# A change to a kernel

A Trainium2 kernel in Tile for eight cores. Each change is traced through the code before it is run; then its result is given, and at the end why.

## The inputs

From the reference program:

~~~python
D_MODEL = 1024
BATCH = 1
SEQ = 512
DEPTH = 1
N_HEADS = 16
HEAD_DIM = 64
N_KV = 4
HPG = N_HEADS // N_KV
ATTN_DIM = N_HEADS * HEAD_DIM
KV_DIM = N_KV * HEAD_DIM
CMP_BLOCK = 32
CMP_STRIDE = 16
CMP_HIDDEN = 256
SEL_BLOCK = 64
N_SEL = 16
WINDOW = 512
Q_BLOCK = 128
FORCE_BONUS = 1e4
LRU_WIDTH = 1024
LRU_BLOCKS = 16
LRU_BW = LRU_WIDTH // LRU_BLOCKS
CONV_W = 4
LRU_C = 8.0
D_FF = -(-8 * D_MODEL // 768) * 256
IN_DIM = ATTN_DIM + 6 * KV_DIM + 3 * N_HEADS + 2 * LRU_WIDTH + 2 * D_MODEL
EPS = 1e-6
kernel_name = "hybrid_nsa_rglru_gated_block"
~~~

The reference program's inputs, by name, type and shape, before any split over the cores:

~~~text
x: bfloat16 [1, 512, 1024]
norm1_g: bfloat16 [1, 1024]
w_in: bfloat16 [1, 1024, 6704]
q_norm_g: bfloat16 [1, 64]
k_norm_g: bfloat16 [1, 3, 64]
cmp_pos_k: bfloat16 [1, 32, 64]
cmp_w1_k: bfloat16 [1, 32, 64, 256]
cmp_b1_k: bfloat16 [1, 256]
cmp_w2_k: bfloat16 [1, 256, 64]
cmp_b2_k: bfloat16 [1, 64]
cmp_pos_v: bfloat16 [1, 32, 64]
cmp_w1_v: bfloat16 [1, 32, 64, 256]
cmp_b1_v: bfloat16 [1, 256]
cmp_w2_v: bfloat16 [1, 256, 64]
cmp_b2_v: bfloat16 [1, 64]
conv_w: bfloat16 [1, 4, 1, 1024]
conv_b: bfloat16 [1, 1024]
lru_wa: bfloat16 [1, 16, 64, 64]
lru_ba: bfloat16 [1, 1024]
lru_wi: bfloat16 [1, 16, 64, 64]
lru_bi: bfloat16 [1, 1024]
lru_lambda: bfloat16 [1, 1024]
w_o_attn: bfloat16 [1, 1024, 1024]
w_o_lru: bfloat16 [1, 1024, 1024]
w_out: bfloat16 [1, 1024, 1024]
norm2_g: bfloat16 [1, 1024]
w_gate: bfloat16 [1, 1024, 2816]
w_up: bfloat16 [1, 1024, 2816]
w_down: bfloat16 [1, 2816, 1024]
~~~

## The kernel

This version passes the check below. Parts that the changes do not touch are left out, as marked.

~~~python
import numpy as np
import ml_dtypes
import concourse.bass as bass
from concourse import mybir
C8 = ("core_a", "core_b", "hbm")
A = mybir.ActivationFunctionType
ALU = mybir.AluOpType
BF = mybir.dt.bfloat16
F16 = mybir.dt.float16
F32 = mybir.dt.float32
EPS = 1e-6
NH = 2
TH = 512 // NH
QT = TH // 128
# ... lines 15 to 31 left out
def _tables():
    p = np.arange(128)
    ident = np.eye(128, dtype=np.float32)
    bones = np.zeros((128, 128), np.float32)
    bones[:64, :64] = 1.0 / 64
    bones[64:, 64:] = 1.0 / 64
    cend = np.arange(31) * 16 + 31
    cb = np.concatenate([ident, bones], 1).astype(ml_dtypes.bfloat16)
    kk = np.arange(-384, 128)
    krel = np.where(kk[None, :] <= p[:, None], kk[None, :], -1e32).astype(np.float32)
    tq = np.arange(4)[None, :, None] * 128 + p[:, None, None]
    crel = np.where(cend[None, None, :] <= tq, cend[None, None, :], -1e32).astype(np.float32)
    tt = np.zeros((128, 32), np.float32)
    tt[:31, :31] = np.eye(31)
    tt[31, :31] = 1.0
    cf = np.concatenate([krel, crel.reshape(128, 124), tt], 1).astype(np.float32)
    sl = np.power(2.0, -8.0 * np.arange(1, 17) / 16).astype(np.float32)
    per = np.zeros((8, 128, 2), np.float32)
    for c in range(8):
        per[c] = -sl[2 * c:2 * c + 2]
# ... lines 52 to 69 stand in the diff
        self.cc = cc
        self.sems = list(cc.sems)
    def __call__(self, ev, src, pattern, how="repeat"):
        s = self.sems.pop(0)
        n = self.cc.remote_dma_broadcast_einops(ev, src, remote_sem=s, **{how: pattern})
        self.cc.wait_inc(s, n, acquire=[ev])
def kernel(tc, ins, outs):
    nc = tc.nc
    cb_np, cf_np, per_np = _tables()
    cb_d = nc.inline_tensor(cb_np, name="tab_cb")
    cf_d = nc.inline_tensor(cf_np, name="tab_cf")
    per_d = nc.inline_tensor(per_np, name="tab_per")
    V, S, P, T, D = nc.vector, nc.scalar, nc.gpsimd, nc.tensor, nc.sync
    with tc.sbuf_pool(name="w", bufs=1) as wp, tc.sbuf_pool(name="t", bufs=2) as tp, \
            tc.psum_pool(name="ps", bufs=1) as pp:
        def W(shape, dt, name):
            return wp.tile(shape, dt, name=name)
        ev_l = W([128, 8, 512], BF, "ev_l")
        ev = {"l": ev_l}
        for h in range(NH):
            ev["a", h] = W([128, 8, TH], BF, f"ev_a{h}")
            ev["m", h] = W([128, 8, TH], BF, f"ev_m{h}")
            ev["x", h] = W([128, 8, TH], BF, f"ev_x{h}")
            ev["s", h] = W([128, 8, QT], F32, f"ev_s{h}")
            for f in range(3):
                ev["g", h, f] = W([128, 8, TH], BF, f"ev_g{h}{f}")
            for u in range(QT):
                ev["o", h, u] = W([128, 8, 128], BF, f"ev_o{h}{u}")
        with tc.collective(replica_groups=[list(range(8))], shared_outs=[e[:] for e in ev.values()],
                           sems=len(ev)) as cc:
            _body(tc, ins, outs, W, tp, pp, ev, _Exchange(cc), cb_d, cf_d, per_d)
def _body(tc, ins, outs, W, tp, pp, ev, xchg, cb_d, cf_d, per_d):
    nc = tc.nc
    V, S, P, T, D = nc.vector, nc.scalar, nc.gpsimd, nc.tensor, nc.sync
    def tmp(shape, dt, name, bufs=2, tag=None):
        return tp.tile(shape, dt, name=name, tag=tag or name, bufs=bufs)
    def k1(shape, dt, name):
        return tmp(shape, dt, name, 10, "k1")
    def big(shape, dt, name):
        return tmp(shape, dt, name, 3, "big")
    def wt(name):
        return tmp([128, 8, 128], BF, name, 7, "wt")
    def mm(shape=(128, 512), dt=F32):
        return pp.tile(list(shape), dt, name="mm", tag="mm", bufs=6)
    def after(inst, other):
        tc.add_manual_dep(inst.ins, other.ins.name, mybir.DependencyInfo(
            mybir.DependencyClass.Sync, mybir.DependencyReason.DATA), reason="group activation tables")
    pid = D.partition_id()
    grp = pid // 2
    def small(name, shape, src, dt=BF):
        t = W(shape, dt, name)
        D.dma_start(out=t[:], in_=src)
        return t
    def col1(src):
        return src.rearrange("(p o) -> p o", o=1)
    def wcols(name, c0):
        t = wt(name)
        D.dma_start(out=t[:], in_=win[:, :, bass.ds(pid * 128 + c0, 128)])
        return t
    def kvpair(t, j0, j1):
        for a, j in enumerate((j0, j1)):
            D.dma_start(out=t[:, :, 64 * a:64 * a + 64], in_=win[:, :, bass.ds(grp * 64 + 1024 + 256 * j, 64)])
    def wload(t, src):
        D.dma_start(out=t[:], in_=src)
        return t
    win = ins["w_in"][0].rearrange("(k p) n -> p k n", p=128)
    x_sb = big([128, 4, 1024], BF, "x_sb")
    xin = ins["x"][0].rearrange("(i p) d -> p i d", p=128)
    D.dma_start(out=x_sb[:, 0], in_=xin[:, 0])
    cb = W([128, 256], BF, "cb")
    D.dma_start(out=cb[:], in_=cb_d[:])
    ident, bones = cb[:, 0:128], cb[:, 128:256]
    for i in range(1, 4):
        D.dma_start(out=x_sb[:, i], in_=xin[:, i])
    g1 = small("g1", [128, 8], ins["norm1_g"][0].rearrange("(k p) -> p k", p=128))
    wq = wcols("wq", 0)
    gq = W([128, 1], BF, "gq")
    for h in range(2):
        D.dma_start(out=gq[64 * h:64 * h + 64], in_=col1(ins["q_norm_g"][0]))
    gk = small("gk", [128, 1], ins["k_norm_g"][0, 1:3].rearrange("a (p o) -> (a p) o", o=1))
    wkk = wt("wkk")
    kvpair(wkk, 2, 4)
    lam = small("lam", [128, 1], col1(ins["lru_lambda"][0]))
    wl = wcols("wl", 2608)
    cw = small("cw", [128, 4], ins["conv_w"][0, :, 0, :].rearrange("i p -> p i"))
# ... lines 155 to 162 stand in the diff
    ba = small("ba", [128, 1], col1(ins["lru_ba"][0]))
    bi = small("bi", [128, 1], col1(ins["lru_bi"][0]))
    per = small("per", [128, 2], per_d[bass.ds(pid, 1)].rearrange("a p n -> (a p) n"), F32)
    cf = small("cf", [128, 668], cf_d[:], F32)
    krel, crel, tt = cf[:, 0:512], cf[:, 512:636], cf[:, 636:668]
    wg_l = wcols("wg_l", 3632)
# ... lines 169 to 179 stand in the diff
            D.dma_start(out=w2[n][:, :, 64 * h:64 * h + 64],
                        in_=ins["cmp_w2_" + n][0].rearrange("(h p) d -> p h d", p=128))
    wm = [wcols("wm0", 4656)]
    wm.append(wcols("wm1", 5680))
    wol = wload(wt("wol"), ins["w_o_lru"][0].rearrange("(k p) n -> p k n", p=128))
    gc = W([128, 1], BF, "gc")
    b2k = W([128, 1], BF, "b2k")
    for h in range(2):
        r = slice(64 * h, 64 * h + 64)
        D.dma_start(out=gc[r], in_=col1(ins["k_norm_g"][0, 0]))
        D.dma_start(out=b2k[r], in_=col1(ins["cmp_b2_k"][0]))
    b2v = small("b2v", [1, 64], ins["cmp_b2_v"][:, :])
    woa = wload(wt("woa"), ins["w_o_attn"][0].rearrange("(k p) n -> p k n", p=128))
    xo = small("xo", [128, 4, 128], xin[:, :, bass.ds(pid * 128, 128)])
    g2 = small("g2", [128, 1], col1(ins["norm2_g"][0]))
    wout = wload(wt("wout"), ins["w_out"][0].rearrange("(k p) n -> p k n", p=128))
    wga = wload(big([128, 8, 352], BF, "wga"), ins["w_gate"][0].rearrange("(k p) n -> p k n", p=128))
    wup = wload(big([128, 8, 352], BF, "wup"), ins["w_up"][0].rearrange("(k p) n -> p k n", p=128))
    wdn = big([128, 8, 3, 128], BF, "wdn")
    wds = ins["w_down"][0].rearrange("(r q) n -> q r n", q=352)
    for f, (f0, fn) in enumerate(((0, 128), (128, 128), (256, 96))):
        D.dma_start(out=wdn[0:fn, :, f], in_=wds[f0:f0 + fn])
    hT = W([128, 8, 512], F16, "hT")
    wai = W([128, 2, 128], BF, "wai")
    P.memset(wai[:], 0.0)
    epst = W([128, 1], F32, "epst")
    V.memset(epst[:], EPS)
    mhalf = W([128, QT], F32, "mhalf")
    V.memset(mhalf[:], -0.5)
    ones = W([128, 128], BF, "ones")
    V.memset(ones[:], 1.0)
    onesf = W([128, 128], F32, "onesf")
    P.memset(onesf[:], 1.0)
    zw = W([128, 512], BF, "zw")
    V.memset(zw[:], 0.0)
    pw = mm()
    for _ in range(14):
        T.matmul(pw[:], zw[:, 0:128], zw[:], start=True, stop=True)
    S.preload_act_table_set("natural_log_exp_and_others")
    ssa = W([128, 4], F32, "ssa")
    ssb = W([128, 4], F32, "ssb")
# ... lines 221 to 256 stand in the diff
            last = T.matmul(p[:], w[:, k], hT[:, k], start=k == 0, stop=k == 7)
        return p
    gqs = W([128, 1], F32, "gqs")
    P.tensor_scalar(gqs[:], gq[:], -0.125, None, op0=ALU.mult)
    sp = W([128, 6], F32, "sp")
    P.tensor_scalar(sp[:, 0:1], lam[:], -1.0, 0.0, op0=ALU.mult, op1=ALU.max)
    cbf = W([128, 1], F32, "cbf")
    P.tensor_copy(cbf[:], cbias[:])
    hb = W([128, 2], F32, "hb")
    P.tensor_scalar(hb[:, 0:1], ba[:], 0.5, None, op0=ALU.mult)
    P.tensor_scalar(hb[:, 1:2], bi[:], 0.5, None, op0=ALU.mult)
    for a, raw in enumerate((war, wir)):
        for b in range(2):
            r = slice(64 * b, 64 * b + 64)
            P.tensor_copy(wai[r, a, r], raw[r])
    dgc = k1([128, 4, 128], BF, "dgc")
    for i in range(4):
        P.tensor_scalar(dgc[:, i], ident, cw[:, i:i + 1], None, op0=ALU.mult)
    S.activation(sp[:, 1:2], lam[:], A.Abs)
    S.activation(sp[:, 1:2], sp[:, 1:2], A.Exp, scale=-1.0)
    S.activation(sp[:, 1:2], sp[:, 1:2], A.Ln, bias=1.0)
    P.tensor_tensor(sp[:, 2:3], sp[:, 0:1], sp[:, 1:2], op=ALU.add)
    P.tensor_scalar(sp[:, 3:4], sp[:, 2:3], 4.0, None, op0=ALU.mult)
    P.tensor_scalar(sp[:, 4:5], sp[:, 2:3], -4.0, None, op0=ALU.mult)
    xbp = W([128, 516], BF, "xbp")
    P.memset(xbp[:, 0:4], 0.0)
    kb2 = [W([128, 512], F32, "kb2"), krel]
    cb2 = W([128, 2, 4, 31], F32, "cb2")
    for h in range(2):
# ... lines 286 to 292 stand in the diff
        sq = tmp([128, 512], BF, "sq", 3)
        S.activation(sq[:, :n], p[:, :n], A.Square)
        return sq
    def hn_mean(sq, n=512):
        pm = mm()
        T.matmul(pm[:, :n], bones, sq[:, :n], start=True, stop=True)
        return pm
    def hn_rsqrt(pm, n=512):
        rr = tmp([128, 512], F32, "rr")
        S.activation(rr[:, :n], pm[:, :n], A.Ln, bias=epst[:])
        S.activation(rr[:, :n], rr[:, :n], A.Exp, scale=-0.5)
        return rr
    def hn_scale(p, rr, gain, out, n=512):
        V.scalar_tensor_tensor(out, p[:, :n], gain, rr[:, :n], op0=ALU.mult, op1=ALU.mult)
    vt = W([128, 4, 128], BF, "vt")
    gts = W([128, 4, 6], F32, "gts")
    def values(i2):
        pv = mm([128, 2, 134])
        for i in range(2):
            for k in range(8):
                ti = 2 * i2 + i
                T.matmul(pv[:, i], hT[:, k, 128 * ti:128 * ti + 128], wv[:, k], start=k == 0, stop=k == 7)
        return pv
    def values_out(i2, pv):
        V.tensor_copy(vt[:, 2 * i2:2 * i2 + 2], pv[:, :, 0:128])
        V.tensor_scalar(gts[:, 2 * i2:2 * i2 + 2], pv[:, :, 128:134], -80.0, None, op0=ALU.max)
    hx = W([128, 2, 2, 31], F32, "hx")
    hu = W([128, 2, 2, 31], F32, "hu")
    hid = W([128, 2, 2, 31], BF, "hid")
    kb = [W([128, 16, 32], BF, "kb" + n) for n in "kv"]
    b1f = [W([128, 2], F32, "b1f" + n) for n in "kv"]
    def blocks(pc, a, l, eng):
        src = pc[64 * a:64 * a + 64]
        dst = kb[a][64 * l:64 * l + 64, :, 0:31].rearrange("p j n -> p n j")
        eng(dst[:, :, 0:8], src[:, 0:496].rearrange("p (n j l) -> p l n j", j=8, l=2)[:, l])
        eng(dst[:, :, 8:16], src[:, 16:512].rearrange("p (n j l) -> p l n j", j=8, l=2)[:, l])
    def positions():
        pq = mm([128, 2, 16], BF)
        for a, n in enumerate("kv"):
            T.transpose(pq[:, a], pos[n][:], ident[0:16, 0:16])
        return pq
# ... lines 334 to 356 stand in the diff
        V.tensor_tensor(hu[:], hu[:], hx[:], op=ALU.mult)
        V.tensor_scalar(hu[:], hu[:], -27.0, None, op0=ALU.max)
    def gelu_act():
        S.activation(hu[:], hu[:], A.Exp, scale=-1.5957691216057308)
        S.activation(hu[:], hu[:], A.Ln, bias=1.0)
        S.activation(hu[:], hu[:], A.Exp, scale=-1.0)
    def gelu_out():
        V.tensor_tensor(hid[:], hx[:], hu[:], op=ALU.mult)
    kcb = W([128, 32], F32, "kcb")
    kcT = W([128, 32], F16, "kcT")
    vc = W([32, 64], BF, "vc")
    def compressed_k():
        pkc = mm([128, 32])
        for f in range(2):
            T.matmul(pkc[:, 0:31], w2["k"][:, f], hid[:, 0, f], start=f == 0, stop=f == 1)
        return pkc
    def compressed_v():
        pvc = mm([32, 64])
        for f in range(2):
            T.matmul(pvc[0:31], hid[:, 1, f], w2["v"][:, f, 0:64], start=f == 0, stop=False)
        T.matmul(pvc[0:31], ones[0:1, 0:31], b2v[:], start=False, stop=True)
        return pvc
    po = [pp.tile([128, TH], F32, name=f"po{h}", tag=f"po{h}", bufs=1) for h in range(NH)]
    attT = [W([128, TH], BF, f"attT{h}") for h in range(NH)]
    class Item:
        def __init__(self, i, h):
            self.i, self.h, self.n = i, h, 128 * (i + 1)
            self.hf, u = divmod(i, QT)
            self.hr = slice(64 * h, 64 * h + 64)
            self.us = slice(128 * u, 128 * u + 128)
        def scores(self):
            i, n = self.i, self.n
            self.pS = [mm() for _ in range(2)]
            for b in range(2):
                T.matmul(self.pS[b][:, 0:n], qT[self.hr, 128 * i:128 * i + 128], kT[b][self.h][self.hr, 0:n],
                         start=True, stop=True)
        def rowmax(self):
            n = self.n
            self.nm = tmp([128, 2], F32, "nm", 9)
            self.sb = [tmp([128, 512], F32, "sb", 6) for _ in range(2)]
            for b in range(2):
                V.tensor_tensor_reduce(out=self.sb[b][:, 0:n], in0=self.pS[b][:, 0:n], in1=kb2[self.h][:, 512 - n:512],
                                       scale=1.0, scalar=3e38, op0=ALU.add, op1=ALU.min,
# ... lines 400 to 448 left out
    def cmp_rowmax(pscs):
        for h in range(2):
            V.tensor_tensor(sbc[:, h], pscs[h][:, :, 0:31], cb2[:, h], op=ALU.add)
        V.tensor_reduce(nmc[:], sbc[:], axis=mybir.AxisListType.X, op=ALU.min)
        V.tensor_scalar(nmc[:], nmc[:], 1e20, None, op0=ALU.min)
        V.tensor_tensor(sbc[:], sbc[:], wide(nmc), op=ALU.subtract)
    def cmp_exp():
        S.activation(sbc[:], sbc[:], A.Exp, scale=-1.0)
    def cmp_weights():
        V.tensor_reduce(smc[:], sbc[:], axis=mybir.AxisListType.X, op=ALU.add)
        V.tensor_scalar(smc[:], smc[:], 1e-30, None, op0=ALU.max)
        V.reciprocal(smc[:], smc[:])
        for h in range(2):
            V.tensor_tensor(smc[:, h], smc[:, h], gts[:, :, 3 * h:3 * h + 1].rearrange("p i o -> p (i o)"),
                            op=ALU.mult)
        V.tensor_tensor(pbc[:], sbc[:], wide(smc), op=ALU.mult)
    def cmp_trans():
        pct = mm([32, 2, 512], BF)
        for h in range(2):
            for i in range(4):
                T.transpose(pct[0:31, h, 128 * i:128 * i + 128], pbc[:, h, i], ident)
        return pct
    def att_end(hf):
        for h in range(2):
            hr = slice(64 * h, 64 * h + 64)
            T.matmul(po[hf][hr], vc[0:31], ptc[0:31, h, hf * TH:hf * TH + TH], start=False, stop=True)
    def att_out(hf):
        V.tensor_copy(attT[hf][:], po[hf][:])
        xchg(ev["a", hf][:], attT[hf][:], "R p f -> S p R f")
    it = [Item(i, h) for i in range(4) for h in range(2)]
    qT = W([128, 512], F16, "qT")
    kk = W([128, 512], F16, "kk")
    ksw = W([128, 512], F16, "ksw")
    kT = [[kk, ksw], [ksw, kk]]
    xc = W([128, 512], BF, "xc")
    gg = W([128, 512], BF, "gg")
    th = [W([128, 512], F32, f"th{a}") for a in range(2)]
    z = W([128, 512], F32, "z")
    av = W([128, 512], F32, "av")
# ... lines 488 to 494 stand in the diff
    elem = {"DVE": V, "POOL": P}
    cp = {"DVE": V.tensor_copy, "ACT": S.copy}
    def step(f):
        steps[f.__name__] = f
        return f
    def keep(name, f):
        def run(e):
            v[name] = f()
        steps[name] = run
    keep("pq", lambda: proj(wq))
    keep("pk", lambda: proj(wkk))
    keep("px", lambda: proj(wl))
    keep("pc", lambda: proj(wkc))
# ... lines 508 to 514 stand in the diff
        keep("rr" + n, lambda n=n: hn_rsqrt(v["rm" + n]))
    @step
    def qT_(e):
        hn_scale(v["pq"], v["rrq"], gqs[:], qT[:])
    @step
    def kk_(e):
        hn_scale(v["pk"], v["rrk"], gk[:], kk[:])
    @step
    def ksw_(e):
        V.tensor_copy(ksw[64:128], kk[0:64])
        V.tensor_copy(ksw[0:64], kk[64:128])
    @step
    def T1(e):
        S.preload_act_table_set("gelu_apprx_tanh_and_others")
    @step
    def T2(e):
        S.preload_act_table_set("natural_log_exp_and_others")
    @step
    def T3(e):
        S.preload_act_table_set("silu_and_others")
    @step
    def xbp_(e):
        cp[e](xbp[:, 4:516], v["px"][:])
    for a in range(2):
        for l in range(2):
            steps[f"bl{a}{l}"] = lambda e, a=a, l=l: blocks(v["pc"], a, l, cp[e])
    @step
    def conv(e):
        v["conv"] = mm()
        for i in range(4):
            T.matmul(v["conv"][:], dgc[:, i], xbp[:, 1 + i:513 + i], start=i == 0, stop=i == 3)
    @step
    def xc_(e):
        if e == "DVE":
            V.tensor_scalar(xc[:], v["conv"][:], cbias[:], None, op0=ALU.add)
        else:
            S.activation(xc[:], v["conv"][:], A.Identity, bias=cbf[:])
    @step
    def gg_(e):
        S.activation(gg[:], v["pg"][:], A.Gelu_apprx_tanh)
    def gate_proj(a):
        p = mm()
        T.matmul(p[:], wai[:, a], xc[:], start=True, stop=True)
        return p
    for a in "01":
        keep("pr" + a, lambda a=int(a): gate_proj(a))
        steps["th" + a] = lambda e, a=a: S.activation(th[int(a)][:], v["pr" + a][:], A.Tanh, scale=0.5,
                                                      bias=hb[:, int(a):int(a) + 1])
    @step
    def z_(e):
        S.activation(z[:], th[0][:], A.Tanh, scale=sp[:, 3:4], bias=sp[:, 3:4])
    @step
    def t1a(e):
        P.tensor_tensor(t1[:], th[1][:], xc[:], op=ALU.mult)
# ... lines 569 to 576 stand in the diff
    @step
    def av_(e):
        S.activation(av[:], th[0][:], A.Exp, scale=sp[:, 4:5], bias=sp[:, 4:5])
    @step
    def om1(e):
        S.activation(om[:], av[:], A.Square)
    @step
    def om2(e):
        V.scalar_tensor_tensor(om[:], om[:], 1.0, z[:], op0=ALU.add, op1=ALU.mult)
        V.tensor_scalar(om[:], om[:], 1e-18, None, op0=ALU.max)
    @step
    def om3(e):
        S.activation(om[:], om[:], A.Ln, scale=0.25)
        S.activation(om[:], om[:], A.Exp, scale=0.5)
    @step
    def scan(e):
        V.tensor_tensor_scan(hsc[:], av[:], t1[:], 0.0, ALU.mult, ALU.add)
    @step
    def lru_o_(e):
        elem[e].tensor_tensor(lru_o[:], hsc[:], gg[:], op=ALU.mult)
        xchg(ev["l"][:], lru_o[:], "R p f -> S p R f")
    keep("pos", positions)
# ... lines 599 to 607 stand in the diff
    steps["gact"] = lambda e: gelu_act()
    steps["gout"] = lambda e: gelu_out()
    keep("pkc", compressed_k)
    keep("pvc", compressed_v)
    steps["kcb"] = lambda e: V.tensor_scalar(kcb[:, 0:31], v["pkc"][:, 0:31], b2k[:], None, op0=ALU.add)
    keep("csq", lambda: hn_square(kcb, 31))
    keep("crm", lambda: hn_mean(v["csq"], 31))
    keep("crr", lambda: hn_rsqrt(v["crm"], 31))
    steps["kcT"] = lambda e: hn_scale(kcb, v["crr"], gc[:], kcT[:, 0:31], 31)
    steps["vc"] = lambda e: V.tensor_copy(vc[0:31], v["pvc"][0:31])
    keep("csc", cmp_scores)
    steps["crow"] = lambda e: cmp_rowmax(v["csc"])
    steps["cexp"] = lambda e: cmp_exp()
    steps["cw"] = lambda e: cmp_weights()
    keep("ctr", cmp_trans)
    for h in range(2):
        steps[f"ptc{h}"] = lambda e, h=h: cp[e](ptc[0:31, h], v["ctr"][0:31, h])
    @step
    def gte(e):
        S.activation(gts[:], gts[:], A.Exp, scale=-1.0)
    @step
    def gtr(e):
        V.tensor_scalar(gts[:], gts[:], 1.0, None, op0=ALU.add)
        V.reciprocal(gts[:], gts[:])
    @step
    def open_(e):
        for h in range(NH):
            T.matmul(po[h][:], zw[:, 0:128], zw[:, 0:TH], start=True, stop=False)
    for n, one in enumerate(it):
        steps[f"sc{n}"] = lambda e, o=one: o.scores()
        steps[f"rw{n}"] = lambda e, o=one: o.rowmax()
        steps[f"ex{n}"] = lambda e, o=one: o.exps()
        steps[f"we{n}"] = lambda e, o=one: o.weights()
        for b, c in enumerate("ab"):
            steps[f"dg{c}{n}"] = lambda e, o=one, b=b: o.diag(b, elem[e])
            steps[f"e{c}{n}"] = lambda e, o=one, b=b: o.evict(b, cp[e])
        steps[f"tr{n}"] = lambda e, o=one: o.trans()
        steps[f"va{n}"] = lambda e, o=one: o.values()
# ... lines 646 to 658 stand in the diff
        for i in range(4):
            T.transpose(p[:, 128 * i:128 * i + 128], xo[:, i], ident)
        return p
    keep("xo", own_x)
# ... lines 663 to 673 stand in the diff
            T.matmul(p[:], zw[:, 0:128], zw[:], start=True, stop=True)
    def half(hf):
        return slice(hf * TH, hf * TH + TH)
    ml = [W([128, TH], F32, f"ml{h}") for h in range(NH)]
# ... lines 678 to 814 stand in the diff
~~~

## The check

Each version is built for the chip and then run in the instruction-level simulator with its race detector on. The run must end, and the outputs must be finite and agree with the reference within bounds. A version can fail by a data race, a semaphore race, a deadlock, NaN or inf, wrong values, a read of memory that it has not written, or a refusal by the build. The simulator fills memory that was never written with NaN and refuses most reads of bytes that still belong to an earlier tile. Tile gives a tile its slot at its first write; tiles of one tag take their slots in the order in which the code first writes them, while other ready work may be reordered; a deadlock over slots is found when the kernel is built.

## Change 1, to the kernel above

~~~diff
--- before.py
+++ after.py
@@ -52,18 +52,23 @@
     return cb, cf, per
 ORDER = """
     pq/PE pk/PE sqq/ACT rmq/PE sqk/ACT px/PE rrq/ACT qT/DVE rmk/PE xbp/DVE pos/PE rrk/ACT pc/PE posc/DVE T1/ACT
-    kk/DVE conv/PE bl10/DVE bl00/ACT bl01/DVE pg/PE xc/ACT ksw/DVE bl11/DVE pr0/PE gg/ACT sc3/PE sc7/PE th0/ACT
-    rw3/DVE pr1/PE z/ACT rw7/DVE val0/PE th1/ACT val1/PE vt0/DVE T2/ACT t1a/POOL sc1/PE vt1/DVE sc6/PE t1b/POOL
-    av/ACT rw1/DVE hid1/PE gte/ACT om1/ACT gtr/DVE ex1/ACT om2/DVE ex3/ACT hid0/PE we1/DVE hs1/DVE dgb1/POOL
-    om3/ACT we3/DVE dga1/POOL rw6/DVE dga3/POOL ex7/ACT t1c/POOL ht1/PE pm1/PE hs0/DVE hb1/DVE dgb3/DVE ex6/ACT
-    scan/DVE we7/DVE ht0/PE tr3/PE mgr1/ACT hb0/DVE dgb7/POOL tr1/PE we6/DVE open/PE ea1/ACT sc0/PE eb3/ACT
-    gin/DVE dgb6/POOL ea3/ACT eb1/ACT dga6/POOL va3/PE va1/PE lru_o/DVE tr6/PE gact/ACT dga7/DVE sc2/PE rw0/DVE
-    ea6/ACT gout/DVE tr7/PE rw2/DVE eb6/ACT pkc/PE ex0/ACT kcb/DVE va6/PE ea7/DVE pvc/PE csq/ACT sc4/PE eb7/ACT
-    vc/DVE we0/DVE crm/PE rw4/DVE crr/ACT dgb0/POOL xo/PE va7/PE ex2/ACT dga0/POOL sc5/PE kcT/DVE tr0/PE rw5/DVE
-    csc/PE eb0/ACT ex4/ACT we2/DVE pm0/PE crow/DVE dgb2/POOL ex5/ACT dga2/POOL we4/DVE xoT/DVE cexp/ACT we5/DVE
-    dga4/POOL ea0/ACT mgr0/ACT cw/DVE va0/PE dga5/POOL tr2/PE eb2/ACT dgb4/POOL T3/ACT dgb5/POOL tr4/PE ea2/DVE
-    ctr/PE eb4/DVE tr5/PE ptc1/ACT ptc0/DVE va2/PE ea5/DVE ea4/ACT ae0/PE eb5/ACT aT0/DVE va4/PE mg/ACT va5/PE
-    ae1/PE aT1/DVE
+    kk/DVE conv/PE bl10/DVE bl01/ACT ksw/DVE pg/PE bl00/DVE xc/ACT bl11/ACT pr0/PE gg/ACT sc5/PE th0/ACT pr1/PE
+    rw5/DVE sc6/PE th1/ACT hid0/PE rw6/DVE z/ACT t1a/POOL T2/ACT sc7/PE hb0/DVE hid1/PE t1b/POOL rw7/DVE ex5/ACT
+    val1/PE hb1/DVE gin/DVE ex6/ACT val0/PE vt1/DVE sc4/PE vt0/DVE gact/ACT pm0/PE rw4/DVE gte/ACT av/ACT gtr/DVE
+    ex4/ACT gout/DVE we6/DVE we5/DVE pvc/PE dga6/POOL pkc/PE vc/DVE pm1/PE kcb/DVE dgb6/POOL mgc0/DVE om1/ACT
+    dga5/POOL csq/ACT we4/DVE ex7/ACT dgb5/POOL om2/DVE dgb4/POOL crm/PE tr5/PE mgc1/DVE crr/ACT xo/PE ea5/ACT
+    open/PE we7/DVE tr6/PE om3/ACT kcT/DVE xoT/DVE dga7/POOL csc/PE dgb7/POOL dga4/DVE crow/DVE ea6/ACT t1c/POOL
+    eb5/ACT mgs1/ACT W3/PE tr7/PE scan/DVE va5/PE eb6/DVE cexp/ACT lru_o/POOL ea7/ACT cw/DVE W5/PE tr4/PE eb7/ACT
+    sc2/PE eb4/ACT va6/PE mgs0/ACT va7/PE ea4/DVE ctr/PE rw2/DVE va4/PE ptc1/DVE sc1/PE ptc0/DVE ex2/ACT sc3/PE
+    sc0/PE rw1/DVE ae1/PE aT1/DVE ex1/ACT rw0/DVE W2/PE pl1/PE we2/DVE rw3/DVE ex0/ACT dga2/POOL dgb2/POOL we1/DVE
+    pl0/PE ex3/ACT ml1/DVE dgb1/POOL dga1/DVE we0/DVE pa1/PE ml0/DVE dga0/POOL T3/ACT we3/DVE dgb0/POOL dga3/DVE
+    tr1/PE dgb3/POOL ma1/DVE tr2/PE ea1/DVE tr0/PE eb1/ACT mb1/DVE ea2/ACT tr3/PE ea0/DVE eb2/ACT va1/PE ea3/DVE
+    eb3/ACT va2/PE eb0/DVE va3/PE va0/PE ae0/PE aT0/DVE W3/PE px1/PE mine1/DVE x21/DVE W2/PE pa0/PE xh1/DVE
+    sqx1/ACT pss1/PE ms1/DVE ma0/DVE mb0/DVE W3/PE gu12/PE rs1/DVE pw1/POOL dr1/DVE spr1/PE px0/PE rb1/ACT
+    gr12/DVE ur12/DVE sg12/ACT gu10/PE x20/DVE mine0/DVE sqx0/ACT xh0/DVE at12/DVE pss0/PE gu11/PE ms0/DVE
+    gr10/DVE ur10/DVE sg10/ACT rs0/DVE at10/DVE pw0/POOL gu00/PE gr11/DVE ur11/DVE sg11/ACT dr0/DVE at11/DVE
+    spr0/PE gu01/PE rb0/ACT ur00/DVE gr00/DVE sg00/ACT at00/DVE gu02/PE gr01/DVE ur01/DVE sg01/ACT at01/DVE
+    dn10/PE gr02/DVE ur02/DVE sg02/ACT at02/DVE dn11/PE fo10/DVE fo11/DVE dn01/PE dn00/PE fo01/DVE fo00/DVE
 """
 class _Exchange:
     def __init__(self, cc):
@@ -155,8 +160,9 @@
     cbias = small("cbias", [128, 1], col1(ins["conv_b"][0]))
     wkc = wt("wkc")
     kvpair(wkc, 0, 1)
-    pos = {}
+    pos, b1 = {}, {}
     for n in "kv":
+        b1[n] = small("b1" + n, [128, 2], ins["cmp_b1_" + n][0].rearrange("(h p) -> p h", p=128))
         pos[n] = small("pos" + n, [16, 128], ins["cmp_pos_" + n][0].rearrange("(j l) d -> j (l d)", l=2))
     war = small("war", [128, 64], ins["lru_wa"][0].rearrange("b k j -> (b k) j"))
     wir = small("wir", [128, 64], ins["lru_wi"][0].rearrange("b k j -> (b k) j"))
@@ -169,11 +175,10 @@
     wv = W([128, 8, 134], BF, "wv")
     kvpair(wv, 3, 5)
     D.dma_start(out=wv[:, :, 128:134], in_=win[:, :, bass.ds(pid * 6 + 2560, 6)])
-    w1, w2, b1 = {}, {}, {}
+    w1, w2 = {}, {}
     for n in "kv":
         w1[n] = big([128, 16, 256], BF, "w1" + n)
         D.dma_start(out=w1[n][:], in_=ins["cmp_w1_" + n][0].rearrange("(j l) d f -> (l d) j f", l=2))
-        b1[n] = small("b1" + n, [128, 2], ins["cmp_b1_" + n][0].rearrange("(h p) -> p h", p=128))
     for n in "kv":
         w2[n] = W([128, 2, 128], BF, "w2" + n)
         for h in range(2 if n == "k" else 1):
@@ -221,36 +226,58 @@
     r1 = W([128, 4], F32, "r1")
     dgr = k1([128, 4, 128], F16, "dgr")
     g1f = W([128, 8], F32, "g1f")
-    for i in range(4):
+    tot = W([128, 4], F32, "tot")
+    P.tensor_copy(g1f[:], g1[:])
+    M = mybir.EngineType
+    start = tc.manual_schedule(engines={M.PE, M.Activation, M.DVE})
+    start.__enter__()
+    def square(i):
         ja = tmp([128, 512], BF, "ja", 3, "sq")
         S.activation(ja[:], x_sb[:, i, 0:512], A.Square, accum_out=ssa[:, i:i + 1])
         jb = tmp([128, 512], BF, "jb", 3, "sq")
         V.tensor_tensor_reduce(out=jb[:], in0=x_sb[:, i, 512:1024], in1=x_sb[:, i, 512:1024], scale=1.0,
                                scalar=0.0, op0=ALU.mult, op1=ALU.add, accum_out=ssb[:, i:i + 1])
-        ci = slice(i, i + 1)
-        V.tensor_scalar(ssb[:, ci], ssb[:, ci], 1.0 / 1024, EPS, op0=ALU.mult, op1=ALU.add)
-        S.activation(r1[:, ci], ssa[:, ci], A.Ln, scale=1.0 / 1024, bias=ssb[:, ci])
-        S.activation(r1[:, ci], r1[:, ci], A.Exp, scale=-0.5)
-        V.tensor_scalar(dgr[:, i], ident, r1[:, ci], None, op0=ALU.mult)
-    P.tensor_copy(g1f[:], g1[:])
-    for i2 in range(2):
-        for k2 in range(4):
-            pt = mm([128, 2, 256])
+    def rms1(i2):
+        c = slice(2 * i2, 2 * i2 + 2)
+        V.tensor_tensor(tot[:, c], ssa[:, c], ssb[:, c], op=ALU.add)
+        S.activation(r1[:, c], tot[:, c], A.Ln, scale=1.0 / 1024, bias=epst[:])
+        S.activation(r1[:, c], r1[:, c], A.Exp, scale=-0.5)
+    def diag1(i2):
+        for i in (2 * i2, 2 * i2 + 1):
+            V.tensor_scalar(dgr[:, i], ident, r1[:, i:i + 1], None, op0=ALU.mult)
+    def turn(i2, k2):
+        pt = mm([128, 2, 256])
+        for a in range(2):
+            for i in range(2):
+                ti, k = 2 * i2 + i, 2 * k2 + a
+                T.matmul(pt[:, a, 128 * i:128 * i + 128], x_sb[:, ti, 128 * k:128 * k + 128], dgr[:, ti],
+                         start=True, stop=True)
+        return pt
+    def turned(i2, k2, pt):
+        ts = slice(256 * i2, 256 * i2 + 256)
+        if k2 % 2 == 0:
+            V.tensor_tensor(hT[:, 2 * k2:2 * k2 + 2, ts], pt[:],
+                            g1[:, 2 * k2:2 * k2 + 2].rearrange("p (a o) -> p a o", o=1).broadcast_to([128, 2, 256]),
+                            op=ALU.mult)
+        else:
             for a in range(2):
-                for i in range(2):
-                    ti = 2 * i2 + i
-                    k = 2 * k2 + a
-                    T.matmul(pt[:, a, 128 * i:128 * i + 128], x_sb[:, ti, 128 * k:128 * k + 128], dgr[:, ti],
-                             start=True, stop=True)
-            ts = slice(256 * i2, 256 * i2 + 256)
-            if k2 % 2 == 0:
-                V.tensor_tensor(hT[:, 2 * k2:2 * k2 + 2, ts], pt[:],
-                                g1[:, 2 * k2:2 * k2 + 2].rearrange("p (a o) -> p a o", o=1).broadcast_to([128, 2, 256]),
-                                op=ALU.mult)
-            else:
-                for a in range(2):
-                    k = 2 * k2 + a
-                    S.activation(hT[:, k, ts], pt[:, a], A.Copy, scale=g1f[:, k:k + 1])
+                k = 2 * k2 + a
+                S.activation(hT[:, k, ts], pt[:, a], A.Copy, scale=g1f[:, k:k + 1])
+    square(0)
+    square(1)
+    rms1(0)
+    square(2)
+    diag1(0)
+    square(3)
+    p0 = [turn(0, k2) for k2 in range(4)]
+    turned(0, 0, p0[0])
+    rms1(1)
+    diag1(1)
+    for k2 in range(1, 4):
+        turned(0, k2, p0[k2])
+    for k2 in range(4):
+        turned(1, k2, turn(1, k2))
+    start.__exit__(None, None, None)
     def proj(w):
         p = mm()
         for k in range(8):
@@ -286,7 +313,6 @@
         P.tensor_scalar(kb2[h][:], krel, per[:, h:h + 1], None, op0=ALU.mult)
     for h in range(2):
         P.tensor_scalar(cb2[:, h].rearrange("p a b -> p (a b)"), crel, per[:, h:h + 1], None, op0=ALU.mult)
-    M = mybir.EngineType
     manual = tc.manual_schedule(engines={M.PE, M.Activation, M.DVE, M.Pool})
     manual.__enter__()
     def hn_square(p, n=512):
@@ -334,23 +360,16 @@
     def positions_out(pq):
         for a in range(2):
             V.tensor_copy(kb[a][:, :, 31:32].rearrange("p j o -> p (j o)"), pq[:, a])
+            V.tensor_copy(b1f[a][:], b1["kv"[a]][:])
     def hidden(a):
-        ph = mm([32, 256])
-        for j in range(16):
-            T.matmul(ph[:], kb[a][:, j], w1["kv"[a]][:, j], start=j == 0, stop=j == 15)
+        ph = mm([128, 2, 32])
+        for f in range(2):
+            for j in range(16):
+                T.matmul(ph[:, f], w1["kv"[a]][:, j, 128 * f:128 * f + 128], kb[a][:, j], start=j == 0, stop=j == 15)
         return ph
-    def hidden_out(ph, copy):
-        hs = tmp([32, 256], F32, "hs")
-        copy(hs[:], ph[:])
-        return hs
-    def hidden_t(a, hs):
-        pht = mm([128, 2, 32])
+    def hidden_bias(a, ph):
         for f in range(2):
-            T.matmul(pht[:, f, 0:31], hs[:, 128 * f:128 * f + 128], tt[0:32, 0:31], start=True, stop=True)
-        return pht
-    def hidden_bias(a, pht):
-        for f in range(2):
-            V.tensor_scalar(hx[:, a, f], pht[:, f, 0:31], b1f[a][:, f:f + 1], None, op0=ALU.add)
+            V.tensor_scalar(hx[:, a, f], ph[:, f, 0:31], ph[:, f, 31:32], b1f[a][:, f:f + 1], op0=ALU.add, op1=ALU.add)
     def gelu_in():
         V.tensor_tensor(hu[:], hx[:], hx[:], op=ALU.mult)
         V.tensor_scalar(hu[:], hu[:], 0.044715, 1.0, op0=ALU.mult, op1=ALU.add)
@@ -488,7 +507,7 @@
     om = W([128, 512], F32, "om")
     t1, hsc = th[1], z
     lru_o = W([128, 512], BF, "lru_o")
-    mgr = [W([128, 512], F16, f"mgr{a}") for a in range(2)]
+    mgr = [W([128, 512], F32, f"mgr{a}") for a in range(2)]
     mg = [W([128, 512], BF, f"mg{a}") for a in range(2)]
     v = {}
     steps = {}
@@ -508,7 +527,13 @@
     keep("pg", lambda: proj(wg_l))
     for a in "01":
         keep("pm" + a, lambda a=int(a): proj(wm[a]))
-        steps["mgr" + a] = lambda e, a=a: cp[e](mgr[int(a)][:], v["pm" + a][:])
+        steps["mgc" + a] = lambda e, a=a: V.tensor_scalar(mgr[int(a)][:], v["pm" + a][:], -43.0, 1e4, op0=ALU.max,
+                                                          op1=ALU.min)
+        steps["mgs" + a] = lambda e, a=int(a): merge_gate(a)
+    def merge_gate(a):
+        S.activation(mgr[a][:], mgr[a][:], A.Exp, scale=-1.0)
+        S.activation(mgr[a][:], mgr[a][:], A.Ln, bias=1.0)
+        S.activation(mg[a][:], mgr[a][:], A.Exp, scale=-1.0)
     for n in "qk":
         keep("sq" + n, lambda n=n: hn_square(v["p" + n]))
         keep("rm" + n, lambda n=n: hn_mean(v["sq" + n]))
@@ -569,8 +594,6 @@
     @step
     def t1b(e):
         P.tensor_tensor(t1[:], t1[:], xc[:], op=ALU.add)
-        for a, n in enumerate("kv"):
-            P.tensor_copy(b1f[a][:], b1[n][:])
     @step
     def t1c(e):
         elem[e].tensor_tensor(t1[:], t1[:], om[:], op=ALU.mult)
@@ -599,9 +622,7 @@
     steps["posc"] = lambda e: positions_out(v["pos"])
     for a in "01":
         keep("hid" + a, lambda a=int(a): hidden(a))
-        steps["hs" + a] = lambda e, a=a: v.__setitem__("hs" + a, hidden_out(v["hid" + a], cp[e]))
-        keep("ht" + a, lambda a=a: hidden_t(int(a), v["hs" + a]))
-        steps["hb" + a] = lambda e, a=a: hidden_bias(int(a), v["ht" + a])
+        steps["hb" + a] = lambda e, a=a: hidden_bias(int(a), v["hid" + a])
         keep("val" + a, lambda a=int(a): values(a))
         steps["vt" + a] = lambda e, a=a: values_out(int(a), v["val" + a])
     steps["gin"] = lambda e: gelu_in()
@@ -646,13 +667,9 @@
     for h in range(NH):
         steps[f"ae{h}"] = lambda e, h=h: att_end(h)
         steps[f"aT{h}"] = lambda e, h=h: att_out(h)
-    @step
-    def mg_(e):
-        for a in range(2):
-            S.activation(mg[a][:], mgr[a][:], A.Tanh, scale=0.5)
     xoT = W([128, 512], BF, "xoT")
     xog = th[0]
-    g2h = W([128, 1], F32, "g2h")
+    g2f = W([128, 1], F32, "g2f")
     idf = W([128, 128], F32, "idf")
     def own_x():
         p = mm([128, 512], BF)
@@ -663,11 +680,7 @@
     @step
     def xoT_(e):
         V.tensor_copy(xoT[:], v["xo"][:])
-        P.tensor_scalar(g2h[:], g2[:], 0.5, None, op0=ALU.mult)
-        P.tensor_copy(idf[:], ident)
-    for entry in ORDER.split():
-        name, e = entry.split("/")
-        steps.get(name, steps.get(name + "_"))(e)
+        V.tensor_scalar(xog[:], xoT[:], g2f[:], None, op0=ALU.mult)
     def warm(n):
         p = mm()
         for _ in range(n):
@@ -678,137 +691,127 @@
     x2 = [W([128, TH], F32, f"x2_{h}") for h in range(NH)]
     mine_x = [W([128, TH], BF, f"mine_x{h}") for h in range(NH)]
     mine_s = [W([128, QT], F32, f"mine_s{h}") for h in range(NH)]
-    pl, pa, px2, pss, rb, s2, dr = {}, {}, {}, {}, {}, {}, {}
+    xh = [W([128, 2, TH], BF, f"xh{h}") for h in range(NH)]
+    ats = [[W([128, TH], BF, f"at{h}{f}") for f in range(3)] for h in range(NH)]
+    for h in range(NH):
+        P.memset(ats[h][2][96:128], 0.0)
+    P.tensor_copy(g2f[:], g2[:])
+    P.tensor_copy(idf[:], ident)
     def colproj(w, src):
         p = mm([128, TH])
         for k in range(8):
             T.matmul(p[:], w[:, k], src(k), start=k == 0, stop=k == 7)
         return p
-    def merge_l(hf):
-        pl[hf] = colproj(wol, lambda k: ev["l"][:, k, half(hf)])
-    def merge_l_out(hf):
-        V.scalar_tensor_tensor(ml[hf][:], mg[1][:, half(hf)], 1.0, pl[hf][:], op0=ALU.add, op1=ALU.mult)
-    def merge_a(hf):
-        pa[hf] = colproj(woa, lambda k: ev["a", hf][:, k])
-    def merge_out(hf):
-        ma = k1([128, TH], F32, "ma")
-        V.scalar_tensor_tensor(ma[:], mg[0][:, half(hf)], 1.0, pa[hf][:], op0=ALU.add, op1=ALU.mult)
-        mb = tmp([128, TH], BF, "mb")
-        V.tensor_tensor(mb[:], ma[:], ml[hf][:], op=ALU.add)
-        xchg(ev["m", hf][:], mb[:], "R p f -> S p R f")
-    def out_x(hf):
-        px2[hf] = colproj(wout, lambda k: ev["m", hf][:, k])
-    def out_x_out(hf):
-        V.scalar_tensor_tensor(mine_x[hf][:], px2[hf][:], g2h[:], xog[:, half(hf)], op0=ALU.mult, op1=ALU.add)
-        xchg(ev["x", hf][:], mine_x[hf][:], "R p f -> S p R f")
-        V.scalar_tensor_tensor(x2[hf][:], px2[hf][:], 0.5, xoT[:, half(hf)], op0=ALU.mult, op1=ALU.add)
-    def ssq(hf):
-        sq = tmp([128, TH], BF, "sqx")
-        S.activation(sq[:], x2[hf][:], A.Square)
-        pss[hf] = mm([128, QT])
-        for u in range(QT):
-            T.matmul(pss[hf][:, u:u + 1], sq[:, 128 * u:128 * u + 128], ones[:, 0:1], start=True, stop=True)
-        V.tensor_copy(mine_s[hf][:], pss[hf][:])
-        xchg(ev["s", hf][:], mine_s[hf][:], "R p f -> S p R f")
     FT = [(0, 128), (128, 128), (256, 96)]
-    def rms_sum(hf):
-        s2[hf] = tmp([128, QT], F32, "s2")
-        V.tensor_reduce(s2[hf][:], ev["s", hf][:].rearrange("p r u -> p u r"), axis=mybir.AxisListType.X, op=ALU.add)
-        P.tensor_scalar(s2[hf][:], s2[hf][:], 1.0 / 1024, EPS, op0=ALU.mult, op1=ALU.add)
-        P.tensor_tensor(s2[hf][:], s2[hf][:], mhalf[:], op=ALU.pow)
-    def rms_diag(hf):
-        dr[hf] = k1([128, QT, 128], F32, "dr")
-        for u in range(QT):
-            V.tensor_scalar(dr[hf][:, u], idf[:], s2[hf][:, u:u + 1], None, op0=ALU.mult)
-    def rms_spread(hf):
-        pr = mm([128, TH])
-        T.matmul(pr[:], onesf[:], dr[hf][:].rearrange("p a b -> p (a b)"), start=True, stop=True)
-        rb[hf] = k1([128, TH], F32, "rb")
-        S.copy(rb[hf][:], pr[:])
-    def gate_up(hf, f):
-        f0, fn = FT[f]
-        pg = mm([128, TH])
-        for k in range(8):
-            T.matmul(pg[0:fn], wga[:, k, f0:f0 + fn], ev["x", hf][:, k], start=k == 0, stop=k == 7)
-        pu = mm([128, TH])
-        for k in range(8):
-            T.matmul(pu[0:fn], wup[:, k, f0:f0 + fn], ev["x", hf][:, k], start=k == 0, stop=k == 7)
-        return pg, pu
-    def scaled(hf, f, pgu):
-        pg, pu = pgu
-        fn = FT[f][1]
-        gr = k1([128, TH], F32, "gr")
-        V.tensor_tensor(gr[0:fn], pg[0:fn], rb[hf][0:fn], op=ALU.mult)
-        sg = tmp([128, TH], BF, "sg")
-        S.activation(sg[0:fn], gr[0:fn], A.Silu)
-        ur = k1([128, TH], F32, "ur")
-        V.tensor_tensor(ur[0:fn], pu[0:fn], rb[hf][0:fn], op=ALU.mult)
-        return sg, ur
-    def act(hf, f, su):
-        fn = FT[f][1]
-        at = ats[hf][f]
-        V.tensor_tensor(at[0:fn], su[0][0:fn], su[1][0:fn], op=ALU.mult)
-        xchg(ev["g", hf, f][:], at[:], "R p f -> S p R f")
-    xh = [W([128, 2, TH], BF, f"xh{hf}") for hf in range(NH)]
-    def split_x2(hf):
-        V.tensor_copy(xh[hf][:, 0], x2[hf][:])
-        V.tensor_tensor(xh[hf][:, 1], x2[hf][:], xh[hf][:, 0], op=ALU.subtract)
-    def down(hf, u):
-        us = slice(128 * u, 128 * u + 128)
-        pf = mm([128, 128])
-        for r in range(2):
-            T.matmul(pf[:], xh[hf][:, r, us], ident, start=r == 0, stop=False)
-        for f, (_, fn) in enumerate(FT):
-            for r in range(8):
-                T.matmul(pf[:], ev["g", hf, f][0:fn, r, us], wdn[0:fn, r, f], start=False, stop=f == 2 and r == 7)
-        fo = W([128, 128], BF, f"fo{hf}{u}")
-        V.tensor_copy(fo[:], pf[:])
-        e = ev["o", hf, u]
-        xchg(e[:], fo[:], "R p f -> S p R f")
-        t0 = hf * TH + 128 * u
-        D.dma_start(out=outs[0][0, t0:t0 + 128], in_=e[:].rearrange("p r f -> p (r f)"))
-    ats = [[W([128, TH], BF, f"at{hf}{f}") for f in range(3)] for hf in range(NH)]
-    for hf in range(NH):
-        P.memset(ats[hf][2][96:128], 0.0)
-    merge_l(0)
-    merge_l(1)
-    merge_l_out(0)
-    merge_l_out(1)
-    V.tensor_scalar(xog[:], xoT[:], g2[:], None, op0=ALU.mult)
-    warm(2)
-    merge_a(0)
-    warm(1)
-    merge_a(1)
-    merge_out(0)
-    merge_out(1)
-    warm(6)
-    out_x(0)
-    out_x_out(0)
-    warm(2)
-    out_x(1)
-    ssq(0)
-    out_x_out(1)
-    warm(2)
-    ssq(1)
-    split_x2(0)
-    warm(2)
-    g00 = gate_up(0, 0)
-    rms_sum(0)
-    rms_diag(0)
-    rms_spread(0)
-    rms_sum(1)
-    su = scaled(0, 0, g00)
-    g01 = gate_up(0, 1)
-    rms_diag(1)
-    act(0, 0, su)
-    rms_spread(1)
-    act(0, 1, scaled(0, 1, g01))
-    act(0, 2, scaled(0, 2, gate_up(0, 2)))
-    for f in range(3):
-        act(1, f, scaled(1, f, gate_up(1, f)))
-        if f == 0:
-            split_x2(1)
-    for hf in range(NH):
-        for u in range(QT):
-            down(hf, u)
+    class Half:
+        def __init__(self, hf):
+            self.hf, self.sl = hf, half(hf)
+            self.g, self.sg, self.ur, self.pf = {}, {}, {}, {}
+        def pl(self):
+            self.ppl = colproj(wol, lambda k: ev["l"][:, k, self.sl])
+        def ml(self):
+            V.tensor_tensor(ml[self.hf][:], mg[1][:, self.sl], self.ppl[:], op=ALU.mult)
+        def pa(self):
+            self.ppa = colproj(woa, lambda k: ev["a", self.hf][:, k])
+        def ma(self):
+            self.tma = k1([128, TH], F32, "ma")
+            V.tensor_tensor(self.tma[:], mg[0][:, self.sl], self.ppa[:], op=ALU.mult)
+        def mb(self):
+            mb = tmp([128, TH], BF, "mb")
+            V.tensor_tensor(mb[:], self.tma[:], ml[self.hf][:], op=ALU.add)
+            xchg(ev["m", self.hf][:], mb[:], "R p f -> S p R f")
+        def px(self):
+            self.ppx = colproj(wout, lambda k: ev["m", self.hf][:, k])
+        def mine(self):
+            m = mine_x[self.hf]
+            V.scalar_tensor_tensor(m[:], self.ppx[:], g2f[:], xog[:, self.sl], op0=ALU.mult, op1=ALU.add)
+            xchg(ev["x", self.hf][:], m[:], "R p f -> S p R f")
+        def x2(self):
+            V.tensor_tensor(x2[self.hf][:], self.ppx[:], xoT[:, self.sl], op=ALU.add)
+        def sqx(self):
+            self.sq = tmp([128, TH], BF, "sqx")
+            S.activation(self.sq[:], x2[self.hf][:], A.Square)
+        def pss(self):
+            self.ss = mm([128, QT])
+            for u in range(QT):
+                T.matmul(self.ss[:, u:u + 1], self.sq[:, 128 * u:128 * u + 128], ones[:, 0:1], start=True, stop=True)
+        def ms(self):
+            V.tensor_copy(mine_s[self.hf][:], self.ss[:])
+            xchg(ev["s", self.hf][:], mine_s[self.hf][:], "R p f -> S p R f")
+        def rs(self):
+            self.s2 = tmp([128, QT], F32, "s2")
+            V.tensor_reduce(self.s2[:], ev["s", self.hf][:].rearrange("p r u -> p u r"), axis=mybir.AxisListType.X,
+                            op=ALU.add)
+        def pw(self):
+            P.tensor_scalar(self.s2[:], self.s2[:], 1.0 / 1024, EPS, op0=ALU.mult, op1=ALU.add)
+            P.tensor_tensor(self.s2[:], self.s2[:], mhalf[:], op=ALU.pow)
+        def dr(self):
+            self.d = k1([128, QT, 128], F32, "dr")
+            for u in range(QT):
+                V.tensor_scalar(self.d[:, u], idf[:], self.s2[:, u:u + 1], None, op0=ALU.mult)
+        def spr(self):
+            self.pr = mm([128, TH])
+            T.matmul(self.pr[:], onesf[:], self.d[:].rearrange("p a b -> p (a b)"), start=True, stop=True)
+        def rb(self):
+            self.r = k1([128, TH], F32, "rb")
+            S.copy(self.r[:], self.pr[:])
+        def xh(self):
+            t = xh[self.hf]
+            V.tensor_copy(t[:, 0], x2[self.hf][:])
+            V.tensor_tensor(t[:, 1], x2[self.hf][:], t[:, 0], op=ALU.subtract)
+        def gu(self, f):
+            f0, fn = FT[f]
+            self.g[f] = [mm([128, TH]) for _ in range(2)]
+            for p, w in zip(self.g[f], (wga, wup)):
+                for k in range(8):
+                    T.matmul(p[0:fn], w[:, k, f0:f0 + fn], ev["x", self.hf][:, k], start=k == 0, stop=k == 7)
+        def gr(self, f):
+            fn = FT[f][1]
+            self.tgr = k1([128, TH], F32, "gr")
+            V.tensor_tensor(self.tgr[0:fn], self.g[f][0][0:fn], self.r[0:fn], op=ALU.mult)
+            self.sg[f] = self.tgr
+        def sgs(self, f):
+            fn = FT[f][1]
+            gr, self.sg[f] = self.sg[f], tmp([128, TH], BF, "sg", 3)
+            S.activation(self.sg[f][0:fn], gr[0:fn], A.Silu)
+        def urs(self, f):
+            fn = FT[f][1]
+            self.ur[f] = k1([128, TH], F32, "ur")
+            V.tensor_tensor(self.ur[f][0:fn], self.g[f][1][0:fn], self.r[0:fn], op=ALU.mult)
+        def at(self, f):
+            fn, a = FT[f][1], ats[self.hf][f]
+            V.tensor_tensor(a[0:fn], self.sg[f][0:fn], self.ur[f][0:fn], op=ALU.mult)
+            xchg(ev["g", self.hf, f][:], a[:], "R p f -> S p R f")
+        def dn(self, u):
+            us = slice(128 * u, 128 * u + 128)
+            self.pf[u] = mm([128, 128])
+            for r in range(2):
+                T.matmul(self.pf[u][:], xh[self.hf][:, r, us], ident, start=r == 0, stop=False)
+            for f, (_, fn) in enumerate(FT):
+                for r in range(8):
+                    T.matmul(self.pf[u][:], ev["g", self.hf, f][0:fn, r, us], wdn[0:fn, r, f], start=False,
+                             stop=f == 2 and r == 7)
+        def fo(self, u):
+            fo = W([128, 128], BF, f"fo{self.hf}{u}")
+            V.tensor_copy(fo[:], self.pf[u][:])
+            e = ev["o", self.hf, u]
+            xchg(e[:], fo[:], "R p f -> S p R f")
+            t0 = self.hf * TH + 128 * u
+            D.dma_start(out=outs[0][0, t0:t0 + 128], in_=e[:].rearrange("p r f -> p (r f)"))
+    for h in range(NH):
+        o = Half(h)
+        for n in "pl ml pa ma mb px mine x2 sqx pss ms rs pw dr spr rb xh".split():
+            steps[f"{n}{h}"] = lambda e, f=getattr(o, n): f()
+        for n, m in (("gu", "gu"), ("gr", "gr"), ("sg", "sgs"), ("ur", "urs"), ("at", "at")):
+            for f in range(3):
+                steps[f"{n}{h}{f}"] = lambda e, g=getattr(o, m), f=f: g(f)
+        for n in ("dn", "fo"):
+            for u in range(QT):
+                steps[f"{n}{h}{u}"] = lambda e, g=getattr(o, n), u=u: g(u)
+    for entry in ORDER.split():
+        name, e = entry.split("/")
+        if name[0] == "W":
+            warm(int(name[1:]))
+        else:
+            steps.get(name, steps.get(name + "_"))(e)
     manual.__exit__(None, None, None)
~~~

### Trace

1. Hunks in order.
   - ORDER: one linear list that now runs to the final stores. Engines change for some steps, `hs*`, `ht*`, `mgr*` and `mg` go, and `mgc*`, `mgs*`, `W*` and the tail steps come in.
   - `b1`: its DMA moves before `pos`.
   - Opening: `square/rms1/diag1/turn/turned` under `start` (PE, ACT, DVE manual); new `tot`; tags "sq" (3), "mm" (6), "k1" (10).
   - `M` moves up.
   - `positions_out` writes `b1f`; `hidden` gives `[128,2,32]` directly; `hidden_bias` takes a PSUM scalar.
   - `mgr` becomes F32; the merge gate is a sigmoid through Exp, Ln, Exp.
   - `t1b` loses the `b1f` copies; `hs*` and `ht*` are removed.
   - `g2h` becomes `g2f`; `xoT_` also writes `xog` (that is, `th[0]`).
   - The tail becomes class `Half`; "sg" has 3 buffers; factors of 0.5 go.

2. Opening: does any engine wait on its own later work? DVE runs jb0, jb1, tot0, jb2, diag 0 and 1, jb3, turned(0,0), tot1, diag 2 and 3. ACT runs sq0, sq1, Ln0, Exp0, sq2, sq3, then Ln1, Exp1. diag0 needs Exp0, which needs only tot0. The four `p0` tiles hold 4 of 6 mm slots, and each `turn(1,k2)` follows the `turned(0,...)` calls. Bias `epst` is memset earlier. (ssa+ssb)/1024+EPS equals the old sum. `g1f` is written by Pool before `start`. No cycle.

3. `hidden`: `T.matmul(ph[:, f], w1[...][:, j, 128 * f:...], kb[a][:, j], start=j == 0, ...)`. Stationary is [128,128] and moving [128,32], both BF; the output is 32 columns. f=0 runs j=0..15 and closes before f=1 opens in the same bank. Does f=1's start destroy f=0? The Trainium skill's PSUM page says `first_mm` clears bits, not data, so finished sums stay readable. Column 31 of `kb` comes from `posc`, columns 0..30 from `bl00..bl11`. `hid0` follows bl00, bl01 and posc; `hid1` follows bl10 and bl11. Every column is written.

4. `V.tensor_scalar(hx[:, a, f], ph[:, f, 0:31], ph[:, f, 31:32], b1f[a][:, f:f + 1], ...)`: are two PSUM operands legal? The PSUM page limits tensor inputs to one and says that pointer scalars do not count; the VectorE page asks two scalars to share a dtype, and both are F32. The old `tt` matrix added row 31 to rows 0..30, so adding column 31 is the same sum. `b1f` is written on DVE in `posc`, before `hb0`. Legal and equal.

5. Merge gate: `mgc` clamps at -43 and 1e4. Exp(43) is about 4.7e18, finite; at 1e4 the Exp gives 0, Ln(1)=0 and Exp(0)=1. Result exp(-ln(1+e^-x)) is sigmoid. The old form was (tanh(x/2)+1) with 0.5 later through `g2h` and the 0.5 in x2; the new `mine` uses `g2f` and `x2` a plain add. Scale agrees.

6. Activation tables: gg, th0, th1 and z sit between T1 and T2. gact, gte, av, ex*, mgs*, om3, crr and cexp follow T2. The last, ex3, precedes T3. After T3 come Square, copies and Silu. No function is caught in a wrong set.

7. mm slots, 6. `trans` is left out; two tiles per item are assumed. Start: pq, pk, rmq, px make 4; rrq and qT bring 2. Middle: sc5 with pr0 is 3; crm with tr5 is 4 after mgc0; xo, eb5's tile and tr6 make 4, less xo after xoT is 3, and csc makes 5. Then sc1 pair, sc3 pair and sc0 pair: rw2 freed sc2 and ptc0 freed ctr, so exactly 6; rw1 then frees two. Tail: tr0 with pa1 gone peaks at 5; px0, pss0 and gu10 with gu11 peak near 6 (x20/mine0 free px0 before pss0, so 5); spr0 with gu01 plus gu00 is 5. Never above 6, so the linear order itself always has a slot.

8. "sb" has 6 slots, two per item: rw5, rw6, rw7 fill it, and rw4 comes after ex5 and ex6 but before we5. Could rw4 wait on we5 behind it on DVE? Only if `weights` reads `sb`; those lines are left out, so nothing is concluded there. The old order had rw6 after ex1, ex3, we1 and we3, which fits either reading. `diag`, `weights` and the evictions otherwise keep a peak of four items between ex and tr (5,6,4,7, then 2,1,0,3), the same as old items 1,3,7,6.

9. "k1", tail: ma, dr, rb, gr, ur, with at most rb1, rb0, a dr and a few gr/ur live, under 10. If diagonals also live there: dga2, dgb2, dgb1, dga1, dga0, dgb0, dga3 are 7 at tr1, then dgb3 and ma1 stay under 10.

10. Accumulation in `po`: `open` precedes va5. hf=1 gets va5, va6, va7, va4, then ae1; hf=0 gets va1, va2, va3, va0, then ae0. Each va follows its ea and eb. `stop` is last in both.

11. Reuse: `xog` is `th[0]`. Its readers z and av precede `xoT/DVE`. `hsc` is `z`, and scan follows om2. `t1c/POOL` follows om3. `lru_o/POOL` has SBUF operands only, so GpSimd meets no PSUM; all `dg*/POOL` steps formerly ran there too, and every new PSUM reader is on DVE or ACT.

12. Pool begins the manual part with `P.tensor_copy(g2f[:], g2[:])`. Even if the `g2` DMA stayed on SP behind wol and woa, these take the 8th and 9th "wt" tiles and wait for wq and wkk. Those are released by pq and pk, needing hT, `g1f` and nothing later on Pool. The gqs and kb2 writes precede in code. No cycle. wup and wdn wait for w1k and w1v, released by hid0 and hid1; wga waits for x_sb.

13. Exchanges: 1 + 2·(a,m,x,s = 4, g = 3, o = 2) = 19 calls against 19 entries of `ev`. All cores run the same list, and each send precedes its reader: mb1 before px1, mine1 before gu12, ms1 before rs1, at** before dn**. Each `ev` is received once, with its own semaphore. Does `W3` index a step? It goes to `warm`, and no step name starts with W.

14. Names in `Half`: methods `ml`, `x2`, `xh` read the lists of `_body`, since class scope does not enclose methods; no attribute shadows a method. `sgs` swaps `self.sg[f]` from gr's tile to the Silu output before `at`. `ats[h][2][96:128]` is zeroed before the full tile is sent.

15. Space: mgr adds 2 KiB, one more sg 512 bytes, tot little; hs gives back 2 KiB. Growth is small.

16. No fault follows from the printed lines. The riskiest new access is the PSUM scalar `ph[:, f, 31:32]`, closed by `posc` writing column 31 and the 32-column matmul; the least certain point is rw4 against the unseen `weights`. The forecast is a pass.

Verdict before the run: it passes the check (chance of passing: 82 in 100).

### Result

The version passed the check.

## Why change 1 passed

A near version read memory that it had not written, or went out of bounds:

~~~text
concourse.bass_interp.WorkerFailure: Worker process crashed during simulation: 1 (exit code 1), 2 (exit code 1), 3 (exit code 1), 4 (exit code 1), 5 (exit code 1), 6 (exit code 1), 7 (exit code 1), 8 (exit code 1)
Worker 1 raised RuntimeError: Attempt to read data for sbuf tensor b1fk_380 (id: 102) accessed memory that's uninitialized
(The other workers' errors are in this exception's `raised`, and on stderr.)
~~~

From that version to this one:

~~~diff
--- before.py
+++ after.py
@@ -161,6 +161,7 @@
     wkc = wt("wkc")
     kvpair(wkc, 0, 1)
-    pos = {}
+    pos, b1 = {}, {}
     for n in "kv":
+        b1[n] = small("b1" + n, [128, 2], ins["cmp_b1_" + n][0].rearrange("(h p) -> p h", p=128))
         pos[n] = small("pos" + n, [16, 128], ins["cmp_pos_" + n][0].rearrange("(j l) d -> j (l d)", l=2))
     war = small("war", [128, 64], ins["lru_wa"][0].rearrange("b k j -> (b k) j"))
@@ -175,9 +176,8 @@
     kvpair(wv, 3, 5)
     D.dma_start(out=wv[:, :, 128:134], in_=win[:, :, bass.ds(pid * 6 + 2560, 6)])
-    w1, w2, b1 = {}, {}, {}
+    w1, w2 = {}, {}
     for n in "kv":
         w1[n] = big([128, 16, 256], BF, "w1" + n)
         D.dma_start(out=w1[n][:], in_=ins["cmp_w1_" + n][0].rearrange("(j l) d f -> (l d) j f", l=2))
-        b1[n] = small("b1" + n, [128, 2], ins["cmp_b1_" + n][0].rearrange("(h p) -> p h", p=128))
     for n in "kv":
         w2[n] = W([128, 2, 128], BF, "w2" + n)
@@ -361,4 +361,5 @@
         for a in range(2):
             V.tensor_copy(kb[a][:, :, 31:32].rearrange("p j o -> p (j o)"), pq[:, a])
+            V.tensor_copy(b1f[a][:], b1["kv"[a]][:])
     def hidden(a):
         ph = mm([128, 2, 32])
@@ -594,6 +595,4 @@
     def t1b(e):
         P.tensor_tensor(t1[:], t1[:], xc[:], op=ALU.add)
-        for a, n in enumerate("kv"):
-            P.tensor_copy(b1f[a][:], b1[n][:])
     @step
     def t1c(e):
~~~

The easiest place to break was the bias `b1f`. The new `ORDER` has `hb0/DVE` ahead of `t1b/POOL`, and `hidden_bias` reads `b1f[a][:, f:f + 1]`. The version passes because `positions_out` writes `V.tensor_copy(b1f[a][:], b1["kv"[a]][:])` for both a. `posc/DVE` stands in the first line of the list, well before `hb0` and `hb1`, and on the same engine. The source `b1` is loaded by DMAs traced earlier still.

In the near version the only writer of `b1f` was `P.tensor_copy(b1f[a][:], b1[n][:])` inside `t1b`. With that order, the code reads `b1f[0]` first and writes it afterwards, so Tile has no earlier write to make the read wait for. The message names `b1fk_380`, the tile of a=0, as uninitialized; the reader is likely `hb0`. The rule is the code's own order plus the checker's refusal to read unwritten bytes.

In the kernel before the change the same copies stood in `t1b`, but its `ORDER` placed `t1b/POOL` before `hb1/DVE` and `hb0/DVE`.

The direct `hidden` product also holds: `posc` fills column 31 of `kb`, the `bl` steps fill columns 0 to 30, and the second PSUM operand is a pointer scalar, which the Trainium skill's PSUM page does not count as a tensor input.

On a chip. No chip run of this version is shown, and a pass in the simulator leaves that open.

The trace in hindsight. The forecast was right. Step 4 decided it: "`b1f` is written on DVE in `posc`, before `hb0`".

Step 11 is false in "all `dg*/POOL` steps formerly ran there too": `dga7` and `dgb3` were on DVE and are now on Pool. Step 12 is false in "Pool begins the manual part with `P.tensor_copy(g2f[:], g2[:])`": the two `P.memset(ats[h][2][96:128], 0.0)` come first. Neither changes the outcome.

Steps 7, 8 and 9 rested on left-out lines: `trans`, `weights` and `diag`. The pass settles the doubt over `rw4` before `we5` for the build: no slot deadlock was found.

To carry over. When a new manual order moves a consumer earlier, check each small operand it reads for a writer that stands earlier in that order, especially one written as a side job inside an unrelated step.
